# A change to a kernel

A Trainium2 kernel in Tile. Each change is traced through the code before it is run; then its result is given, and at the end why.

## The inputs

From the reference program:

~~~python
D_MODEL = 1024
BATCH = 1
SEQ = 512
DEPTH = 2
MLA_HEADS = 8
MLA_Q_LORA = 256
MLA_KV_LORA = 128
MLA_NOPE = 64
MLA_ROPE = 32
MLA_V = 64
MLA_WIDTH = MLA_HEADS * MLA_V
DIFF_HEADS = 4
DIFF_HEAD_DIM = 64
DIFF_WIDTH = DIFF_HEADS * 2 * DIFF_HEAD_DIM
DIFF_ROT = DIFF_HEAD_DIM // 4
ROPE_THETA = 500000.0
Q_BLOCK = 128
DEEPNORM_ALPHA = (2 * DEPTH) ** 0.25
DEEPNORM_BETA = (8 * DEPTH) ** -0.25
LN_EPS = 1e-5
RMS_EPS = 1e-6
IN_SPLITS = (MLA_Q_LORA, MLA_KV_LORA, MLA_ROPE, MLA_WIDTH,
             DIFF_WIDTH, DIFF_WIDTH, DIFF_WIDTH, DIFF_WIDTH, 2 * D_MODEL)
IN_COLS = sum(IN_SPLITS)
kernel_name = "hybrid_mla_diffattn_gated_deepnorm"
_drawn_inputs = setup_inputs
def setup_inputs(seed: int = 0) -> dict:
    key = jax.random.key(seed)
    ks = jax.random.split(key, 16)
    f32 = jnp.float32
    def nrm(k, shape, scale):
        return jax.random.normal(k, shape, f32) * scale
    return {
        "x": jax.random.normal(ks[0], (BATCH, SEQ, D_MODEL), f32),
        "w_in": nrm(ks[1], (DEPTH, D_MODEL, IN_COLS), D_MODEL ** -0.5),
        "g_q": 1.0 + nrm(ks[2], (DEPTH, MLA_Q_LORA), 0.02),
        "w_q_up": nrm(ks[3], (DEPTH, MLA_Q_LORA, MLA_HEADS * (MLA_NOPE + MLA_ROPE)), MLA_Q_LORA ** -0.5),
        "g_kv": 1.0 + nrm(ks[4], (DEPTH, MLA_KV_LORA), 0.02),
        "w_kv_up": nrm(ks[5], (DEPTH, MLA_KV_LORA, MLA_HEADS * (MLA_NOPE + MLA_V)), MLA_KV_LORA ** -0.5),
        "diff_lambda": nrm(ks[6], (DEPTH, 4, DIFF_HEAD_DIM), 0.1),
        "g_diff": 1.0 + nrm(ks[7], (DEPTH, 2 * DIFF_HEAD_DIM), 0.02),
        "w_branch_a": nrm(ks[8], (DEPTH, MLA_WIDTH, D_MODEL), MLA_WIDTH ** -0.5),
        "w_branch_b": nrm(ks[9], (DEPTH, DIFF_WIDTH, D_MODEL), DIFF_WIDTH ** -0.5),
        "b_merge": nrm(ks[10], (DEPTH, 2 * D_MODEL), 0.02),
        "w_out": nrm(ks[11], (DEPTH, D_MODEL, D_MODEL), D_MODEL ** -0.5 * DEEPNORM_BETA),
        "ln_gamma": 1.0 + nrm(ks[12], (DEPTH, D_MODEL), 0.02),
        "ln_beta": nrm(ks[13], (DEPTH, D_MODEL), 0.02),
    }
def setup_inputs(seed=0):
    import zlib
    import numpy as np
    out = dict(_drawn_inputs(seed))
    spreads = {}
    factors = {'g_q': 8.0,
     'w_q_up': 3.677,
     'g_kv': 8.0,
     'w_kv_up': 3.32,
     'diff_lambda': 3.052,
     'g_diff': 8.0,
     'w_branch_a': 3.306,
     'b_merge': 8.0}
    for name, (base, spread) in spreads.items():
        noise = np.random.default_rng([zlib.crc32(name.encode()), seed]).standard_normal(out[name].shape)
        drawn = base * np.exp(spread * noise) if base else spread * noise
        out[name] = __import__('jax').numpy.asarray(drawn.astype(out[name].dtype))
    for name, factor in factors.items():
        out[name] = (out[name] * factor).astype(out[name].dtype)
    return out
~~~

## The kernel

This version passes the check below.

~~~python
import math
from contextlib import ExitStack
import numpy as np
import concourse.bass as bass
import concourse.tile as tile
from concourse import mybir
from concourse.masks import make_identity
from concourse._compat import with_exitstack
F32 = mybir.dt.float32
F32R = mybir.dt.float32r
AF = mybir.ActivationFunctionType
ALU = mybir.AluOpType
AX = mybir.AxisListType
DEPTH = 2
DM = 1024
SEQ = 512
P = 128
NT = SEQ // P
KC = DM // P
EPS_RMS = 1e-6
EPS_DIFF = 1e-5
EPS_LN = 1e-5
ALPHA = (2 * DEPTH) ** 0.25
LAM_INIT = [0.8 - 0.6 * math.exp(-0.3 * l) for l in range(DEPTH)]
O_CQ, O_CKV, O_KR, O_GA, O_QD, O_KD, O_VD, O_GB, O_GT = (
    0, 256, 384, 416, 928, 1440, 1952, 2464, 2976)
SLOTS = (
    ["cq0", "cq1", "ckv", "kr", "ga0", "kvup", "qup0", "qup1"]
    + ["qd0", "kd0", "ga1", "qd1", "kd1", "ga2", "ga3"]
    + ["vd0", "gb0", "gtA0", "brA0", "gtA1", "vd1", "gb1", "qd2", "kd2", "gtA2", "brA1", "gtA3"]
    + ["vd2", "gb2", "qd3", "kd3", "gtA4", "brA2", "gtA5", "vd3", "gb3", "gtA6", "brA3", "gtA7"]
    + ["gtB0", "gtB1", "brB0", "gtB2", "gtB3", "brB1", "gtB4", "gtB5", "brB2", "gtB6", "gtB7", "brB3"]
    + [f"o{n}{k}" for n in range(4) for k in range(2)]
)
NS = len(SLOTS)
C_BM, C_GQ, C_GKV, C_GD, C_DL, NPRM = 0, 16, 18, 19, 20, 276
@with_exitstack
def hybrid_trunk(ctx: ExitStack, tc: tile.TileContext, x, xT, wts, prm, gb, tab, out):
    nc = tc.nc
    PSUM = bass.MemoryType.PSUM
    cst = ctx.enter_context(tc.tile_pool(name="cst", bufs=1))
    sb = ctx.enter_context(tc.tile_pool(name="sb", bufs=1))
    ps = ctx.enter_context(tc.tile_pool(name="ps", bufs=1, space=PSUM))
    dram = ctx.enter_context(tc.tile_pool(name="dram", bufs=1, space=bass.MemoryType.DRAM))
    uid = [0]
    def nm(s):
        uid[0] += 1
        return f"{s}_{uid[0]}"
    BUFS = dict(wr=2, wl=3, wh=4, qm=16, vs=8, lat=8, kv=4, y=8, tmp=4, p=8, pt=4, g=2)
    def t2(tag, dt=F32, w=512):
        return sb.tile([P, w], dt, tag=tag, name=nm(tag), bufs=BUFS[tag])
    def small(w, tag="sm", bufs=10):
        return sb.tile([P, w], F32, tag=f"{tag}{w}", name=nm(tag), bufs=bufs)
    PB = dict(acc=3, sc=2, tr=2, pv=1)
    def pt_(tag):
        return ps.tile([P, 512], F32, tag=tag, name=nm("ps" + tag), bufs=PB[tag])
    def fr(ap):
        return ap.bitcast(F32)
    ident = cst.tile([P, P], F32, name="ident")
    make_identity(nc, ident)
    ones = cst.tile([P, 1], F32, name="ones")
    nc.vector.memset(ones, 1.0)
    mhalf = cst.tile([P, 8], F32, name="mhalf")
    nc.vector.memset(mhalf, -0.5)
    xH = cst.tile([P, KC, SEQ], F32R, name="xH")
    xL = cst.tile([P, KC, SEQ], F32R, name="xL")
    tabs = cst.tile([P, 5, SEQ], F32, name="tabs")
    M_E, M_O, T_KR, T_COS, T_SIN = (tabs[:, i, :] for i in range(5))
    prms = cst.tile([P, DEPTH, NPRM], F32, name="prms")
    def load(src):
        raw = t2("wr", F32, 1024)
        nc.sync.dma_start(raw, src)
        return raw
    def slot(l, name):
        raw = load(wts[l, SLOTS.index(name)])
        hi, lo = t2("wh", F32R, 1024), t2("wl", F32R, 1024)
        nc.scalar.copy(hi, raw)
        nc.gpsimd.tensor_tensor(lo, raw, fr(hi), ALU.subtract)
        return hi, lo
    for i in range(KC // 2):
        raw = load(xT[:, i * 1024:(i + 1) * 1024])
        h = xH[:, 2 * i:2 * i + 2, :].rearrange("p a b -> p (a b)")
        nc.scalar.copy(h, raw)
        nc.vector.tensor_tensor(xL[:, 2 * i:2 * i + 2, :].rearrange("p a b -> p (a b)"),
                                raw, fr(h), ALU.subtract)
    nc.sync.dma_start(prms, prm)
    nc.sync.dma_start(tabs, tab)
    def mm3(o, lh, ll, rh, rl, start, stop):
        nc.tensor.matmul(o, lhsT=lh, rhs=rh, start=start, stop=False)
        nc.tensor.matmul(o, lhsT=lh, rhs=rl, start=False, stop=False)
        nc.tensor.matmul(o, lhsT=ll, rhs=rh, start=False, stop=stop)
    def proj(l, name, tag="acc"):
        hi, lo = slot(l, name)
        acc = pt_(tag)
        for k in range(KC):
            mm3(acc, hi[:, k * P:(k + 1) * P], lo[:, k * P:(k + 1) * P],
                xH[:, k, :], xL[:, k, :], k == 0, k == KC - 1)
        return acc
    def bcast(col):
        b = pt_("tr")
        for t in range(NT):
            nc.tensor.transpose(b[:, t * P:(t + 1) * P], col[:, t:t + 1].broadcast_to([P, P]), ident)
        return b
    def silu2(acc):
        th = t2("tmp")
        nc.scalar.activation(th, acc, AF.Tanh, scale=0.5)
        g = t2("g")
        nc.vector.scalar_tensor_tensor(g, th, 1.0, acc, ALU.add, ALU.mult)
        return g
    def split(full, tag, scale=None):
        h, lo = t2(tag, F32R), t2(tag, F32R)
        if scale is None:
            nc.scalar.copy(h, full)
            nc.vector.tensor_tensor(lo, full, fr(h), ALU.subtract)
        else:
            nc.scalar.mul(h, full, scale)
            nc.vector.scalar_tensor_tensor(lo, full, scale, fr(h), ALU.mult, ALU.subtract)
        return h, lo
    def soft(S, sums):
        m = small(1)
        nc.vector.tensor_reduce(m, S, axis=AX.X, op=ALU.max, negate=True)
        p = t2("p")
        nc.scalar.activation(p, S, AF.Exp, bias=m, scale=1.0, accum_out=sums)
        return p
    def keyT(pts, c):
        b = pt_("tr")
        for t in range(NT):
            nc.tensor.transpose(b[:, t * P:(t + 1) * P], pts[t][:, c * P:(c + 1) * P], ident)
        h, lo = t2("pt", F32R), t2("pt", F32R)
        nc.scalar.copy(h, b)
        nc.vector.tensor_tensor(lo, b, fr(h), ALU.subtract)
        return h, lo
    def layer(l):
        pr = prms[:, l, :]
        x1 = None
        prod = small(128, "dl", 1)
        dl = pr[:, C_DL:C_DL + 256].rearrange("p (a b c) -> p a b c", a=2, b=2)
        nc.vector.tensor_tensor(prod.rearrange("p (a c) -> p a c", a=2), dl[:, :, 0, :], dl[:, :, 1, :], ALU.mult)
        ex = small(2)
        nc.vector.tensor_reduce(ex, prod.rearrange("p (a c) -> p a c", a=2), axis=AX.X, op=ALU.add)
        nc.scalar.activation(ex, ex, AF.Exp)
        nlam = small(1, "nl", 2)
        nc.vector.scalar_tensor_tensor(nlam, ex[:, 1:2], -LAM_INIT[l], ex[:, 0:1], ALU.add, ALU.subtract)
        gsc = small(1, "gs", 2)
        nc.vector.tensor_scalar(gsc, pr[:, C_GD:C_GD + 1], 0.5 * (1.0 - LAM_INIT[l]), None, ALU.mult)
        bh = small(16, "bh", 2)
        nc.vector.tensor_scalar(bh, pr[:, C_BM:C_BM + 16], 0.5, None, ALU.mult)
        cg, sq = [], []
        for j, name in enumerate(("cq0", "cq1", "ckv")):
            acc = proj(l, name)
            c = t2("qm")
            col = C_GQ + j
            nc.scalar.activation(c, acc, AF.Copy, scale=pr[:, col:col + 1])
            s = t2("tmp")
            nc.scalar.activation(s, acc, AF.Square)
            cg.append(c)
            sq.append(s)
        acc = proj(l, "kr")
        krt = t2("tmp")
        nc.vector.tensor_tensor(krt, acc, T_KR, ALU.mult)
        ss = pt_("tr")
        for t in range(NT):
            tk = slice(t * P, (t + 1) * P)
            nc.tensor.matmul(ss[:, t:t + 1], lhsT=sq[0][:, tk], rhs=ones, start=True, stop=False)
            nc.tensor.matmul(ss[:, t:t + 1], lhsT=sq[1][:, tk], rhs=ones, start=False, stop=True)
            nc.tensor.matmul(ss[:, 4 + t:5 + t], lhsT=sq[2][:, tk], rhs=ones, start=True, stop=True)
        ms = small(8)
        nc.vector.tensor_scalar(ms[:, 0:4], ss[:, 0:4], 1.0 / 256, EPS_RMS, ALU.mult, ALU.add)
        nc.vector.tensor_scalar(ms[:, 4:8], ss[:, 4:8], 1.0 / 128, EPS_RMS, ALU.mult, ALU.add)
        rs = small(8)
        nc.gpsimd.tensor_tensor(rs, ms, mhalf, ALU.pow)
        bq = bcast(rs[:, 0:4])
        lat = []
        for j in range(2):
            nc.vector.tensor_tensor(cg[j], cg[j], bq, ALU.mult)
        bk = bcast(rs[:, 4:8])
        nc.vector.tensor_tensor(cg[2], cg[2], bk, ALU.mult)
        for j in (2, 0, 1):
            lat.append(split(cg[j], "lat"))
        ckv, cq = lat[0], lat[1:]
        KE = t2("kv", F32R), t2("kv", F32R)
        KO = t2("kv", F32R), t2("kv", F32R)
        krs = t2("tmp")
        nc.scalar.copy(krs[0:64], krt[64:128])
        nc.vector.tensor_tensor(krt[0:64], krt[0:64], krs[0:64], ALU.add)
        nc.scalar.copy(KO[0][0:64], krt[0:64])
        nc.vector.tensor_tensor(KO[1][0:64], krt[0:64], fr(KO[0][0:64]), ALU.subtract)
        for i in range(2):
            nc.scalar.copy(KE[i][64:128], fr(KO[i][0:64]))
        gate_acc = {}
        def gateA(c):
            gate_acc[c] = silu2(proj(l, f"ga{c}"))
        gateA(0)
        kvh, kvl = slot(l, "kvup")
        VS = []
        for t in range(NT):
            acc = pt_("acc")
            tk = slice(t * P, (t + 1) * P)
            mm3(acc, ckv[0][:, tk], ckv[1][:, tk], kvh[:, 512:1024], kvl[:, 512:1024], True, True)
            av = acc.rearrange("p (c e d) -> p c e d", e=2, d=64)
            for half in range(2):
                v = t2("vs", F32R)
                vv = v.rearrange("p (c e s d) -> p c e s d", e=2, s=2, d=64)
                a = av[:, 2 * half:2 * half + 2]
                for e in range(2):
                    nc.scalar.copy(vv[:, :, e, e, :], a[:, :, e, :])
                    nc.vector.tensor_tensor(vv[:, :, e, 1 - e, :], a[:, :, e, :], fr(vv[:, :, e, e, :]), ALU.subtract)
                VS.append(v)
        def keys(c):
            acc = pt_("acc")
            ck = slice(c * P, (c + 1) * P)
            mm3(acc, kvh[:, ck], kvl[:, ck], ckv[0], ckv[1], True, True)
            for e, K in enumerate((KE, KO)):
                r = slice(64 * e, 64 * e + 64)
                nc.scalar.copy(K[0][r], acc[r])
                nc.vector.tensor_tensor(K[1][r], acc[r], fr(K[0][r]), ALU.subtract)
        qup = [None, None]
        def query(h):
            if h % 4 == 0:
                qup[h // 4] = slot(l, f"qup{h // 4}")
            qh, ql = qup[h // 4]
            acc = pt_("acc")
            for k in range(2):
                o = ((h % 4) * 2 + k) * P
                mm3(acc, qh[:, o:o + P], ql[:, o:o + P], cq[k][0], cq[k][1], k == 0, k == 1)
            f = t2("tmp")
            nc.vector.tensor_tensor(f, acc, M_O if h % 2 else M_E, ALU.mult)
            return split(f, "qm")
        yA, yB, opair = [], [], [None, None]
        def mla_head(h, q):
            c, e = h // 2, h % 2
            KH, KL = KO if e else KE
            if e == 0:
                opair[0] = t2("tmp")
                opair[1] = small(8)
            sums = opair[1].rearrange("p (t e) -> p t e", e=2)
            pts = []
            for t in range(NT):
                S = pt_("sc")
                tk = slice(t * P, (t + 1) * P)
                mm3(S, q[0][:, tk], q[1][:, tk], KH, KL, True, True)
                pts.append(soft(S, sums[:, t, e:e + 1]))
            pv = pt_("pv")
            for kc in range(NT):
                ph, pl = keyT(pts, kc)
                v = VS[2 * kc + h // 4][:, (h % 4) * P:(h % 4 + 1) * P]
                nc.tensor.matmul(pv, lhsT=v, rhs=ph, start=kc == 0, stop=False)
                nc.tensor.matmul(pv, lhsT=v, rhs=pl, start=False, stop=kc == NT - 1)
            o = opair[0]
            a, b = slice(64 * e, 64 * e + 64), slice(64 - 64 * e, 128 - 64 * e)
            lo = t2("tmp")
            nc.scalar.copy(lo[a], pv[b])
            nc.vector.tensor_tensor(o[a], pv[a], lo[a], ALU.add)
            if e == 1:
                r = small(8)
                nc.vector.reciprocal(r, opair[1])
                rx = t2("tmp")
                nc.vector.tensor_scalar(rx.rearrange("p (a b) -> p a b", a=8),
                                        r.unsqueeze(2).broadcast_to([P, 8, 64]), 0.5, None, ALU.mult)
                b = pt_("tr")
                for t in range(NT):
                    nc.tensor.transpose(b[:, t * P:(t + 1) * P], rx[:, t * P:(t + 1) * P], ident)
                g = gate_acc.pop(c)
                nc.vector.tensor_tensor(g, g, b, ALU.mult)
                nc.gpsimd.tensor_tensor(o, o, g, ALU.mult)
                yA.append(split(o, "y"))
        mask = list(range(8, 16)) + list(range(8)) + list(range(16, 32))
        def rotary(acc):
            s = t2("tmp")
            nc.vector.stream_shuffle(s, acc, mask)
            nc.gpsimd.tensor_tensor(s, s, T_SIN, ALU.mult)
            f = t2("tmp")
            nc.vector.tensor_tensor(f, acc, T_COS, ALU.mult)
            nc.vector.tensor_tensor(f, f, s, ALU.add)
            return f
        A, B = slice(0, 64), slice(64, 128)
        def diff_q(h):
            f = rotary(proj(l, f"qd{h}"))
            TA, TB = t2("qm", F32R), t2("qm", F32R)
            nc.scalar.mul(TA[A], f[A], 0.125)
            nc.scalar.mul(TB[B], f[B], 0.125)
            nc.vector.scalar_tensor_tensor(TA[B], f[A], 0.125, fr(TA[A]), ALU.mult, ALU.subtract)
            nc.vector.scalar_tensor_tensor(TB[A], f[B], 0.125, fr(TB[B]), ALU.mult, ALU.subtract)
            return TA, TB
        def diff_k(h):
            f = rotary(proj(l, f"kd{h}"))
            KA, KB, KL = (t2("qm", F32R) for _ in range(3))
            nc.scalar.copy(KA[A], f[A])
            nc.scalar.copy(KB[B], f[B])
            nc.scalar.copy(KA[B], fr(KA[A]))
            nc.scalar.copy(KB[A], fr(KB[B]))
            nc.vector.tensor_tensor(KL[A], f[A], fr(KA[A]), ALU.subtract)
            nc.vector.tensor_tensor(KL[B], f[B], fr(KB[B]), ALU.subtract)
            return KA, KB, KL
        def diff_v(h):
            acc = proj(l, f"vd{h}")
            f = t2("tmp")
            nc.scalar.copy(f, acc)
            b = pt_("tr")
            for t in range(NT):
                nc.tensor.transpose(b[:, t * P:(t + 1) * P], f[:, t * P:(t + 1) * P], ident)
            h_, l_ = t2("kv", F32R), t2("kv", F32R)
            nc.scalar.copy(h_, b)
            nc.vector.tensor_tensor(l_, b, fr(h_), ALU.subtract)
            return h_, l_
        def diff_head(h, q, k, v, g):
            TA, TB = q
            KA, KB, KL = k
            s1, s2 = small(4), small(4)
            pts = []
            for t in range(NT):
                tk = slice(t * P, (t + 1) * P)
                S = pt_("sc")
                nc.tensor.matmul(S, lhsT=TA[:, tk], rhs=KA, start=True, stop=False)
                nc.tensor.matmul(S, lhsT=TA[A, tk], rhs=KL[A], start=False, stop=True)
                p1 = soft(S, s1[:, t:t + 1])
                S = pt_("sc")
                nc.tensor.matmul(S, lhsT=TB[:, tk], rhs=KB, start=True, stop=False)
                nc.tensor.matmul(S, lhsT=TB[B, tk], rhs=KL[B], start=False, stop=True)
                p2 = soft(S, s2[:, t:t + 1])
                cf = small(1)
                nc.vector.reciprocal(cf, s2[:, t:t + 1])
                nc.vector.scalar_tensor_tensor(cf, cf, nlam, s1[:, t:t + 1], ALU.mult, ALU.mult)
                nc.vector.scalar_tensor_tensor(p1, p2, cf, p1, ALU.mult, ALU.add)
                pts.append(p1)
            pv = pt_("pv")
            for kc in range(NT):
                ph, pl = keyT(pts, kc)
                kk = slice(kc * P, (kc + 1) * P)
                mm3(pv, v[0][:, kk], v[1][:, kk], ph, pl, kc == 0, kc == NT - 1)
            sq = t2("tmp")
            nc.scalar.activation(sq, pv, AF.Square)
            ss = pt_("tr")
            for t in range(NT):
                nc.tensor.matmul(ss[:, t:t + 1], lhsT=sq[:, t * P:(t + 1) * P], rhs=ones, start=True, stop=True)
            e = small(4)
            nc.vector.scalar_tensor_tensor(e, s1, EPS_DIFF, s1, ALU.mult, ALU.mult)
            nc.vector.scalar_tensor_tensor(e, ss[:, 0:4], 1.0 / 128, e, ALU.mult, ALU.add)
            r = small(4)
            nc.gpsimd.tensor_tensor(r, e, mhalf[:, 0:4], ALU.pow)
            b = bcast(r)
            nc.vector.scalar_tensor_tensor(g, b, gsc, g, ALU.mult, ALU.mult)
            y = t2("tmp")
            nc.vector.tensor_tensor(y, pv, g, ALU.mult)
            yB.append(split(y, "lat"))
        br = [None, None]
        def branch(which, c, ys):
            if c % 2 == 0:
                br[which] = slot(l, f"br{'AB'[which]}{c // 2}")
            bhh, bll = br[which]
            acc = pt_("acc")
            for k in range(4):
                o = ((c % 2) * 4 + k) * P
                mm3(acc, bhh[:, o:o + P], bll[:, o:o + P], ys[k][0], ys[k][1], k == 0, k == 3)
            return acc
        def gate(which, c):
            acc = proj(l, f"gt{'AB'[which]}{c}")
            th = t2("tmp")
            col = which * 8 + c
            nc.scalar.activation(th, acc, AF.Tanh, bias=bh[:, col:col + 1], scale=0.5)
            return th
        mA = []
        def mergeA(c, th):
            acc = branch(0, c, yA)
            m = t2("vs")
            nc.vector.scalar_tensor_tensor(m, th, 1.0, acc, ALU.add, ALU.mult)
            mA.append(m)
        keys(0)
        q = query(0)
        qd, kd, vd, gB = {}, {}, {}, {}
        fill = {
            0: [lambda: qd.setdefault(0, diff_q(0))],
            1: [lambda: kd.setdefault(0, diff_k(0)), lambda: gateA(1)],
            2: [],
            3: [lambda: qd.setdefault(1, diff_q(1))],
            4: [lambda: kd.setdefault(1, diff_k(1)), lambda: gateA(2)],
            5: [],
            6: [lambda: gateA(3)],
            7: [],
        }
        for h in range(8):
            nq = None
            mla_head(h, q)
            if h < 7:
                if h % 2 == 1:
                    keys((h + 1) // 2)
                nq = query(h + 1)
            for f in fill[h]:
                f()
            q = nq
        vd[0] = diff_v(0)
        gB[0] = silu2(proj(l, "gb0"))
        hold = {}
        dfill = {
            0: ["gA0", "mA0", "gA1", "mA1", "v1", "b1", "q2", "k2", "gA2", "mA2", "gA3", "mA3"],
            1: ["v2", "b2", "q3", "k3", "gA4", "mA4", "gA5", "mA5"],
            2: ["v3", "b3", "gA6", "mA6", "gA7", "mA7"],
            3: [],
        }
        for h in range(4):
            diff_head(h, qd[h], kd[h], vd[h], gB[h])
            for f in dfill[h]:
                i = int(f[-1])
                if f[0] == "g":
                    hold[i] = gate(0, i)
                elif f[0] == "m":
                    mergeA(i, hold.pop(i))
                elif f[0] == "v":
                    vd[i] = diff_v(i)
                elif f[0] == "b":
                    gB[i] = silu2(proj(l, f"gb{i}"))
                elif f[0] == "q":
                    qd[i] = diff_q(i)
                elif f[0] == "k":
                    kd[i] = diff_k(i)
        merged = []
        for c2 in range(4):
            ths = [gate(1, 2 * c2), gate(1, 2 * c2 + 1)]
            for i in range(2):
                c = 2 * c2 + i
                acc = branch(1, c, yB)
                th = ths[i]
                nc.vector.scalar_tensor_tensor(th, th, 1.0, acc, ALU.add, ALU.mult)
                nc.vector.tensor_tensor(th, th, mA[c], ALU.add)
                merged.append(split(th, "qm", 0.5))
        src = x if l == 0 else xs
        R = {}
        for n in range(2):
            for t in range(NT):
                R[t, n] = t2("y")
                nc.sync.dma_start(R[t, n], src[t * P:(t + 1) * P, n * 512:(n + 1) * 512])
        gbt = []
        for i in range(4):
            v = t2("p")
            nc.sync.dma_start(v, gb[l, :, i * 512:(i + 1) * 512])
            gbt.append(v)
        st = [small(12, "bn", 4) for _ in range(NT)]
        for n in range(4):
            ws = [slot(l, f"o{n}{k}") for k in range(2)]
            for t in range(NT):
                tk = slice(t * P, (t + 1) * P)
                acc = pt_("acc")[:, 0:256]
                for k in range(KC):
                    wh, wl = ws[k // 4]
                    o = (k % 4) * 256
                    mm3(acc, merged[k][0][:, tk], merged[k][1][:, tk],
                        wh[:, o:o + 256], wl[:, o:o + 256], k == 0, k == KC - 1)
                r = R[t, n // 2][:, (n % 2) * 256:(n % 2) * 256 + 256]
                nc.vector.scalar_tensor_tensor(r, r, ALPHA, acc, ALU.mult, ALU.add)
                if n % 2 == 1:
                    nc.vector.bn_stats(st[t][:, 3 * n - 3:3 * n + 3], R[t, n // 2])
                if n < 3:
                    continue
                mv = small(2)
                nc.vector.bn_aggr(mv, st[t])
                ve = small(1)
                nc.vector.tensor_scalar(ve, mv[:, 1:2], EPS_LN, None, ALU.add)
                rstd = small(1)
                nc.gpsimd.tensor_tensor(rstd, ve, mhalf[:, 0:1], ALU.pow)
                nmr = small(1)
                nc.vector.scalar_tensor_tensor(nmr, mv[:, 0:1], -1.0, rstd, ALU.mult, ALU.mult)
                for i in range(2):
                    r = R[t, i]
                    nc.scalar.activation(r, r, AF.Identity, bias=nmr, scale=rstd)
                    nc.vector.tensor_tensor(r, r, gbt[i], ALU.mult)
                    nc.gpsimd.tensor_tensor(r, r, gbt[2 + i], ALU.add)
                    dst = out if l == DEPTH - 1 else xs
                    nc.sync.dma_start(dst[tk, i * 512:(i + 1) * 512], r)
                    if l < DEPTH - 1:
                        b = pt_("tr")
                        for j in range(4):
                            nc.tensor.transpose(b[:, j * P:(j + 1) * P], r[:, j * P:(j + 1) * P], ident)
                        bv = b.rearrange("p (a b) -> p a b", a=4)
                        nc.scalar.copy(xH[:, 4 * i:4 * i + 4, tk], bv)
                        nc.vector.tensor_tensor(xL[:, 4 * i:4 * i + 4, tk], bv, fr(xH[:, 4 * i:4 * i + 4, tk]), ALU.subtract)
    xs = dram.tile([SEQ, DM], F32, name="x_scratch")
    for l in range(DEPTH):
        layer(l)
def _fm(w, cols):
    a = w[:, cols]
    k = w.shape[0] // P
    return a.reshape(k, P, -1).transpose(1, 0, 2)
def _pack(i, l):
    w_in, qu, kvu = i["w_in"][l], i["w_q_up"][l], i["w_kv_up"][l]
    r = np.arange
    kr = O_KR + r(32)
    krs = O_KR + np.concatenate([r(16, 32), r(16)])
    outs = []
    for s in SLOTS:
        c = int(s[-1]) if s[-1].isdigit() else 0
        if s.startswith("cq"):
            a = _fm(w_in, O_CQ + c * P + r(P))
        elif s == "ckv":
            a = _fm(w_in, O_CKV + r(P))
        elif s == "kr":
            a = _fm(w_in, np.concatenate([kr, kr, krs, krs]))
        elif s[:2] in ("ga", "qd", "kd", "vd", "gb"):
            o = dict(ga=O_GA, qd=O_QD, kd=O_KD, vd=O_VD, gb=O_GB)[s[:2]]
            a = _fm(w_in, o + c * P + r(P))
        elif s.startswith("gt"):
            a = _fm(w_in, O_GT + (DM if s[2] == "B" else 0) + c * P + r(P))
        elif s.startswith("qup"):
            hs = []
            for h in range(4 * c, 4 * c + 4):
                no, ro = h * 96 + r(64), h * 96 + 64 + r(32)
                sw = h * 96 + 64 + np.concatenate([r(16, 32), r(16)])
                hs.append(_fm(qu, np.concatenate([no, ro, sw] if h % 2 == 0 else [ro, sw, no])))
            a = np.stack(hs, 1)
        elif s == "kvup":
            no = np.concatenate([h * P + r(64) for h in range(8)])
            v = np.concatenate([h * P + 64 + r(64) for h in range(8)])
            a = kvu[:, np.concatenate([no, v])]
        elif s.startswith("br"):
            w = i["w_branch_a" if s[2] == "A" else "w_branch_b"][l]
            a = np.stack([_fm(w, (2 * c + cc) * P + r(P)) for cc in range(2)], 1)
        else:
            n = int(s[1])
            w = i["w_out"][l][4 * c * P:(4 * c + 4) * P]
            a = _fm(w, n * 256 + r(256))
        outs.append(a.reshape(P, 1024))
    return np.stack(outs)
def _tables():
    def cs(half):
        e = -np.arange(half, dtype=np.float32) / np.float32(half)
        inv = np.power(500000.0, e.astype(np.float64)).astype(np.float32)
        a = (np.arange(SEQ, dtype=np.float32)[:, None] * inv[None]).astype(np.float64)
        c, s = np.cos(a).T, np.sin(a).T
        return np.concatenate([c, c]), np.concatenate([-s, s])
    c32, s32 = cs(16)
    c16, s16 = cs(8)
    sc = 1.0 / math.sqrt(96)
    no = np.full((64, SEQ), sc)
    rp = np.concatenate([c32 * sc, s32 * sc])
    one, zero = np.ones((48, SEQ)), np.zeros((48, SEQ))
    t = [np.concatenate([no, rp]), np.concatenate([rp, no]),
         np.concatenate([c32, c32, s32, s32]),
         np.concatenate([c16, one, c16, one]), np.concatenate([s16, zero, s16, zero])]
    return np.stack(t, 1).astype(np.float32)
def _layout(i):
    i = {k: np.asarray(v) for k, v in i.items()}
    x = np.ascontiguousarray(i["x"][0])
    xT = x.T.reshape(KC, P, SEQ).transpose(1, 0, 2).reshape(P, KC * SEQ)
    prm = []
    for l in range(DEPTH):
        prm.append(np.concatenate([
            i["b_merge"][l].reshape(16, P).T, i["g_q"][l].reshape(2, P).T, i["g_kv"][l].reshape(1, P).T,
            i["g_diff"][l].reshape(1, P).T, np.broadcast_to(i["diff_lambda"][l].reshape(1, 256), (P, 256))], 1))
    gb = np.stack([np.broadcast_to(np.concatenate([i["ln_gamma"][l], i["ln_beta"][l]])[None], (P, 2 * DM))
                   for l in range(DEPTH)])
    a = dict(x=x, xT=xT, wts=np.stack([_pack(i, l) for l in range(DEPTH)]), prm=np.stack(prm, 1), gb=gb, tab=_tables())
    return {k: np.ascontiguousarray(v) for k, v in a.items()}
_INS = ["x", "xT", "wts", "prm", "gb", "tab"]
def _build(arrays):
    import concourse.bacc as _bacc
    nc = _bacc.Bacc("TRN2", target_bir_lowering=False, num_devices=1)
    args = [nc.dram_tensor(f"in_{n}_dram", arrays[n].shape, F32, kind="ExternalInput").ap() for n in _INS]
    args.append(nc.dram_tensor("out_0_dram", (SEQ, DM), F32, kind="ExternalOutput").ap())
    with tile.TileContext(nc) as tc:
        hybrid_trunk(tc, *args)
    return nc
def kernel(**inputs):
    from concourse.bass_utils import run_bass_kernel_spmd as _run
    arrays = _layout(inputs)
    nc = _build(arrays)
    r = _run(nc, [{f"in_{n}_dram": arrays[n] for n in _INS}], core_ids=[0])
    return r.results[0]["out_0_dram"].reshape(1, SEQ, DM)
~~~

## The check

Each version is built for the chip and then run in the instruction-level simulator with its race detector on. The run must end, and the outputs must be finite and agree with the reference within bounds. A version can fail by a data race, a semaphore race, a deadlock, NaN or inf, wrong values, a read of memory that it has not written, or a refusal by the build. The simulator fills memory that was never written with NaN and refuses most reads of bytes that still belong to an earlier tile. Tile gives a tile its slot at its first write; tiles of one tag take their slots in the order in which the code first writes them, while other ready work may be reordered; a deadlock over slots is found when the kernel is built. The race detector takes semaphore waits and drains, with what follows from them, as order. Queue order serves between TensorE's matmuls and transposes, except in the row-tile case below; on another engine it does not order a compute instruction's write after an earlier compute instruction's read, whatever the distance. It also counts as data races, when nothing orders them, two engines on one PSUM bank and 32-partition quadrant, reads included; two matmuls from different row tiles of one tiling mode into one bank and quadrant; and two Pool instructions in which different Q7 cores both read or both write the same 16 partitions, the cores being counted from each operand's start partition. A wait on an engine's compute instruction covers its earlier compute instructions. Most reads of SBUF or PSUM bytes last written under another tensor's name are refused, padding included.

## Change 1, to the kernel above

~~~diff
--- before.py
+++ after.py
@@ -20,6 +20,7 @@
 EPS_RMS = 1e-6
 EPS_DIFF = 1e-5
 EPS_LN = 1e-5
+MLA_SCALE = 1.0 / math.sqrt(96)
 ALPHA = (2 * DEPTH) ** 0.25
 LAM_INIT = [0.8 - 0.6 * math.exp(-0.3 * l) for l in range(DEPTH)]
 O_CQ, O_CKV, O_KR, O_GA, O_QD, O_KD, O_VD, O_GB, O_GT = (
@@ -27,8 +28,8 @@
 SLOTS = (
     ["cq0", "cq1", "ckv", "kr", "ga0", "kvup", "qup0", "qup1"]
     + ["qd0", "kd0", "ga1", "qd1", "kd1", "ga2", "ga3"]
-    + ["vd0", "gb0", "gtA0", "brA0", "gtA1", "vd1", "gb1", "qd2", "kd2", "gtA2", "brA1", "gtA3"]
-    + ["vd2", "gb2", "qd3", "kd3", "gtA4", "brA2", "gtA5", "vd3", "gb3", "gtA6", "brA3", "gtA7"]
+    + ["vd00", "vd01", "gb0", "gtA0", "brA0", "gtA1", "gb1", "qd2", "kd2", "gtA2", "brA1", "gtA3"]
+    + ["vd10", "vd11", "gb2", "qd3", "kd3", "gtA4", "brA2", "gtA5", "gb3", "gtA6", "brA3", "gtA7"]
     + ["gtB0", "gtB1", "brB0", "gtB2", "gtB3", "brB1", "gtB4", "gtB5", "brB2", "gtB6", "gtB7", "brB3"]
     + [f"o{n}{k}" for n in range(4) for k in range(2)]
 )
@@ -46,7 +47,7 @@
     def nm(s):
         uid[0] += 1
         return f"{s}_{uid[0]}"
-    BUFS = dict(wr=2, wl=3, wh=4, qm=16, vs=8, lat=8, kv=4, y=8, tmp=4, p=8, pt=4, g=2)
+    BUFS = dict(wr=2, wl=3, wh=3, qm=16, vs=8, lat=8, kv=8, y=8, tmp=4, p=8, pt=4, g=2)
     def t2(tag, dt=F32, w=512):
         return sb.tile([P, w], dt, tag=tag, name=nm(tag), bufs=BUFS[tag])
     def small(w, tag="sm", bufs=10):
@@ -64,8 +65,8 @@
     nc.vector.memset(mhalf, -0.5)
     xH = cst.tile([P, KC, SEQ], F32R, name="xH")
     xL = cst.tile([P, KC, SEQ], F32R, name="xL")
-    tabs = cst.tile([P, 5, SEQ], F32, name="tabs")
-    M_E, M_O, T_KR, T_COS, T_SIN = (tabs[:, i, :] for i in range(5))
+    tabs = cst.tile([P, 3, SEQ], F32, name="tabs")
+    T_MLA, T_COS, T_SIN = (tabs[:, i, :] for i in range(3))
     prms = cst.tile([P, DEPTH, NPRM], F32, name="prms")
     def load(src):
         raw = t2("wr", F32, 1024)
@@ -77,14 +78,11 @@
         nc.scalar.copy(hi, raw)
         nc.gpsimd.tensor_tensor(lo, raw, fr(hi), ALU.subtract)
         return hi, lo
-    for i in range(KC // 2):
-        raw = load(xT[:, i * 1024:(i + 1) * 1024])
-        h = xH[:, 2 * i:2 * i + 2, :].rearrange("p a b -> p (a b)")
-        nc.scalar.copy(h, raw)
-        nc.vector.tensor_tensor(xL[:, 2 * i:2 * i + 2, :].rearrange("p a b -> p (a b)"),
-                                raw, fr(h), ALU.subtract)
-    nc.sync.dma_start(prms, prm)
-    nc.sync.dma_start(tabs, tab)
+    def load_x(k):
+        raw = t2("p")
+        nc.sync.dma_start(raw, xT[:, k * SEQ:(k + 1) * SEQ])
+        nc.scalar.copy(xH[:, k, :], raw)
+        nc.vector.tensor_tensor(xL[:, k, :], raw, fr(xH[:, k, :]), ALU.subtract)
     def mm3(o, lh, ll, rh, rl, start, stop):
         nc.tensor.matmul(o, lhsT=lh, rhs=rh, start=start, stop=False)
         nc.tensor.matmul(o, lhsT=lh, rhs=rl, start=False, stop=False)
@@ -96,6 +94,25 @@
             mm3(acc, hi[:, k * P:(k + 1) * P], lo[:, k * P:(k + 1) * P],
                 xH[:, k, :], xL[:, k, :], k == 0, k == KC - 1)
         return acc
+    def first(l, names):
+        if l == 0:
+            nc.sync.dma_start(prms, prm)
+            ws = []
+            for i, n in enumerate(names):
+                ws.append(slot(l, n))
+                for k in range(3 * i, min(3 * i + 3, KC)):
+                    load_x(k)
+            nc.sync.dma_start(tabs, tab)
+        else:
+            ws = [slot(l, n) for n in names]
+        accs = [pt_("acc") for _ in names]
+        for hf in ((0, 512),) if l == 0 else ((0, 256), (256, 512)):
+            tk = slice(*hf)
+            for acc, (hi, lo) in zip(accs, ws):
+                for k in range(KC):
+                    mm3(acc[:, tk], hi[:, k * P:(k + 1) * P], lo[:, k * P:(k + 1) * P],
+                        xH[:, k, tk], xL[:, k, tk], k == 0, k == KC - 1)
+        return accs
     def bcast(col):
         b = pt_("tr")
         for t in range(NT):
@@ -132,6 +149,7 @@
         return h, lo
     def layer(l):
         pr = prms[:, l, :]
+        A, B = slice(0, 64), slice(64, 128)
         x1 = None
         prod = small(128, "dl", 1)
         dl = pr[:, C_DL:C_DL + 256].rearrange("p (a b c) -> p a b c", a=2, b=2)
@@ -146,8 +164,8 @@
         bh = small(16, "bh", 2)
         nc.vector.tensor_scalar(bh, pr[:, C_BM:C_BM + 16], 0.5, None, ALU.mult)
         cg, sq = [], []
-        for j, name in enumerate(("cq0", "cq1", "ckv")):
-            acc = proj(l, name)
+        accs = first(l, ("cq0", "cq1", "ckv"))
+        for j, acc in enumerate(accs):
             c = t2("qm")
             col = C_GQ + j
             nc.scalar.activation(c, acc, AF.Copy, scale=pr[:, col:col + 1])
@@ -157,7 +175,7 @@
             sq.append(s)
         acc = proj(l, "kr")
         krt = t2("tmp")
-        nc.vector.tensor_tensor(krt, acc, T_KR, ALU.mult)
+        nc.vector.tensor_tensor(krt[64:128], acc[64:128], T_MLA[64:128], ALU.mult)
         ss = pt_("tr")
         for t in range(NT):
             tk = slice(t * P, (t + 1) * P)
@@ -181,12 +199,14 @@
         KE = t2("kv", F32R), t2("kv", F32R)
         KO = t2("kv", F32R), t2("kv", F32R)
         krs = t2("tmp")
-        nc.scalar.copy(krs[0:64], krt[64:128])
-        nc.vector.tensor_tensor(krt[0:64], krt[0:64], krs[0:64], ALU.add)
-        nc.scalar.copy(KO[0][0:64], krt[0:64])
-        nc.vector.tensor_tensor(KO[1][0:64], krt[0:64], fr(KO[0][0:64]), ALU.subtract)
+        r1, r2, r12 = slice(64, 96), slice(96, 128), slice(64, 128)
+        nc.scalar.copy(krs[r1], krt[r2])
+        nc.vector.tensor_tensor(krt[r1], krt[r1], krs[r1], ALU.add)
+        nc.scalar.mul(KE[0][r1], krt[r1], MLA_SCALE)
+        nc.vector.scalar_tensor_tensor(KE[1][r1], krt[r1], MLA_SCALE, fr(KE[0][r1]), ALU.mult, ALU.subtract)
         for i in range(2):
-            nc.scalar.copy(KE[i][64:128], fr(KO[i][0:64]))
+            nc.scalar.copy(KE[i][r2], fr(KE[i][r1]))
+            nc.scalar.copy(KO[i][r12], fr(KE[i][r12]))
         gate_acc = {}
         def gateA(c):
             gate_acc[c] = silu2(proj(l, f"ga{c}"))
@@ -212,8 +232,8 @@
             mm3(acc, kvh[:, ck], kvl[:, ck], ckv[0], ckv[1], True, True)
             for e, K in enumerate((KE, KO)):
                 r = slice(64 * e, 64 * e + 64)
-                nc.scalar.copy(K[0][r], acc[r])
-                nc.vector.tensor_tensor(K[1][r], acc[r], fr(K[0][r]), ALU.subtract)
+                nc.scalar.mul(K[0][A], acc[r], MLA_SCALE)
+                nc.vector.scalar_tensor_tensor(K[1][A], acc[r], MLA_SCALE, fr(K[0][A]), ALU.mult, ALU.subtract)
         qup = [None, None]
         def query(h):
             if h % 4 == 0:
@@ -224,7 +244,7 @@
                 o = ((h % 4) * 2 + k) * P
                 mm3(acc, qh[:, o:o + P], ql[:, o:o + P], cq[k][0], cq[k][1], k == 0, k == 1)
             f = t2("tmp")
-            nc.vector.tensor_tensor(f, acc, M_O if h % 2 else M_E, ALU.mult)
+            nc.vector.tensor_tensor(f, acc, T_MLA, ALU.mult)
             return split(f, "qm")
         yA, yB, opair = [], [], [None, None]
         def mla_head(h, q):
@@ -273,7 +293,6 @@
             nc.vector.tensor_tensor(f, acc, T_COS, ALU.mult)
             nc.vector.tensor_tensor(f, f, s, ALU.add)
             return f
-        A, B = slice(0, 64), slice(64, 128)
         def diff_q(h):
             f = rotary(proj(l, f"qd{h}"))
             TA, TB = t2("qm", F32R), t2("qm", F32R)
@@ -284,39 +303,42 @@
             return TA, TB
         def diff_k(h):
             f = rotary(proj(l, f"kd{h}"))
-            KA, KB, KL = (t2("qm", F32R) for _ in range(3))
+            KA, KB, KLA, KLB = (t2("qm", F32R) for _ in range(4))
             nc.scalar.copy(KA[A], f[A])
             nc.scalar.copy(KB[B], f[B])
-            nc.scalar.copy(KA[B], fr(KA[A]))
-            nc.scalar.copy(KB[A], fr(KB[B]))
-            nc.vector.tensor_tensor(KL[A], f[A], fr(KA[A]), ALU.subtract)
-            nc.vector.tensor_tensor(KL[B], f[B], fr(KB[B]), ALU.subtract)
-            return KA, KB, KL
-        def diff_v(h):
-            acc = proj(l, f"vd{h}")
-            f = t2("tmp")
-            nc.scalar.copy(f, acc)
-            b = pt_("tr")
-            for t in range(NT):
-                nc.tensor.transpose(b[:, t * P:(t + 1) * P], f[:, t * P:(t + 1) * P], ident)
-            h_, l_ = t2("kv", F32R), t2("kv", F32R)
-            nc.scalar.copy(h_, b)
-            nc.vector.tensor_tensor(l_, b, fr(h_), ALU.subtract)
-            return h_, l_
+            nc.vector.tensor_tensor(KLA[A], f[A], fr(KA[A]), ALU.subtract)
+            nc.vector.tensor_tensor(KLB[B], f[B], fr(KB[B]), ALU.subtract)
+            for x in (KA, KLA):
+                nc.scalar.copy(x[B], fr(x[A]))
+            for x in (KB, KLB):
+                nc.scalar.copy(x[A], fr(x[B]))
+            return KA, KLA, KB, KLB
+        def diff_v(c):
+            ws = [slot(l, f"vd{c}{i}") for i in range(2)]
+            out = []
+            for hf in range(2):
+                acc = pt_("acc")
+                for i in range(2):
+                    tk = slice((2 * hf + i) * P, (2 * hf + i + 1) * P)
+                    for k in range(KC):
+                        o = (k % 4) * 256
+                        mm3(acc[:, i * 256:(i + 1) * 256], xH[:, k, tk], xL[:, k, tk],
+                            ws[k // 4][0][:, o:o + 256], ws[k // 4][1][:, o:o + 256], k == 0, k == KC - 1)
+                out.append(split(acc, "kv"))
+            return out
         def diff_head(h, q, k, v, g):
             TA, TB = q
-            KA, KB, KL = k
             s1, s2 = small(4), small(4)
             pts = []
             for t in range(NT):
                 tk = slice(t * P, (t + 1) * P)
                 S = pt_("sc")
-                nc.tensor.matmul(S, lhsT=TA[:, tk], rhs=KA, start=True, stop=False)
-                nc.tensor.matmul(S, lhsT=TA[A, tk], rhs=KL[A], start=False, stop=True)
+                nc.tensor.matmul(S, lhsT=TA[:, tk], rhs=k[0], start=True, stop=False)
+                nc.tensor.matmul(S, lhsT=TA[:, tk], rhs=k[1], start=False, stop=True)
                 p1 = soft(S, s1[:, t:t + 1])
                 S = pt_("sc")
-                nc.tensor.matmul(S, lhsT=TB[:, tk], rhs=KB, start=True, stop=False)
-                nc.tensor.matmul(S, lhsT=TB[B, tk], rhs=KL[B], start=False, stop=True)
+                nc.tensor.matmul(S, lhsT=TB[:, tk], rhs=k[2], start=True, stop=False)
+                nc.tensor.matmul(S, lhsT=TB[:, tk], rhs=k[3], start=False, stop=True)
                 p2 = soft(S, s2[:, t:t + 1])
                 cf = small(1)
                 nc.vector.reciprocal(cf, s2[:, t:t + 1])
@@ -326,8 +348,9 @@
             pv = pt_("pv")
             for kc in range(NT):
                 ph, pl = keyT(pts, kc)
-                kk = slice(kc * P, (kc + 1) * P)
-                mm3(pv, v[0][:, kk], v[1][:, kk], ph, pl, kc == 0, kc == NT - 1)
+                o = (kc % 2) * 256 + (h % 2) * P
+                vh, vl = v[kc // 2]
+                mm3(pv, vh[:, o:o + P], vl[:, o:o + P], ph, pl, kc == 0, kc == NT - 1)
             sq = t2("tmp")
             nc.scalar.activation(sq, pv, AF.Square)
             ss = pt_("tr")
@@ -392,13 +415,13 @@
         gB[0] = silu2(proj(l, "gb0"))
         hold = {}
         dfill = {
-            0: ["gA0", "mA0", "gA1", "mA1", "v1", "b1", "q2", "k2", "gA2", "mA2", "gA3", "mA3"],
-            1: ["v2", "b2", "q3", "k3", "gA4", "mA4", "gA5", "mA5"],
-            2: ["v3", "b3", "gA6", "mA6", "gA7", "mA7"],
+            0: ["gA0", "mA0", "gA1", "mA1", "b1", "q2", "k2", "gA2", "mA2", "gA3", "mA3"],
+            1: ["v1", "b2", "q3", "k3", "gA4", "mA4", "gA5", "mA5"],
+            2: ["b3", "gA6", "mA6", "gA7", "mA7"],
             3: [],
         }
         for h in range(4):
-            diff_head(h, qd[h], kd[h], vd[h], gB[h])
+            diff_head(h, qd[h], kd[h], vd[h // 2], gB[h])
             for f in dfill[h]:
                 i = int(f[-1])
                 if f[0] == "g":
@@ -493,9 +516,11 @@
         elif s == "ckv":
             a = _fm(w_in, O_CKV + r(P))
         elif s == "kr":
-            a = _fm(w_in, np.concatenate([kr, kr, krs, krs]))
-        elif s[:2] in ("ga", "qd", "kd", "vd", "gb"):
-            o = dict(ga=O_GA, qd=O_QD, kd=O_KD, vd=O_VD, gb=O_GB)[s[:2]]
+            a = _fm(w_in, np.concatenate([kr, krs, kr, krs]))
+        elif s.startswith("vd"):
+            a = _fm(w_in, O_VD + int(s[2]) * 256 + r(256))[:, 4 * c:4 * c + 4]
+        elif s[:2] in ("ga", "qd", "kd", "gb"):
+            o = dict(ga=O_GA, qd=O_QD, kd=O_KD, gb=O_GB)[s[:2]]
             a = _fm(w_in, o + c * P + r(P))
         elif s.startswith("gt"):
             a = _fm(w_in, O_GT + (DM if s[2] == "B" else 0) + c * P + r(P))
@@ -504,7 +529,7 @@
             for h in range(4 * c, 4 * c + 4):
                 no, ro = h * 96 + r(64), h * 96 + 64 + r(32)
                 sw = h * 96 + 64 + np.concatenate([r(16, 32), r(16)])
-                hs.append(_fm(qu, np.concatenate([no, ro, sw] if h % 2 == 0 else [ro, sw, no])))
+                hs.append(_fm(qu, np.concatenate([no, ro, sw])))
             a = np.stack(hs, 1)
         elif s == "kvup":
             no = np.concatenate([h * P + r(64) for h in range(8)])
@@ -528,12 +553,8 @@
         return np.concatenate([c, c]), np.concatenate([-s, s])
     c32, s32 = cs(16)
     c16, s16 = cs(8)
-    sc = 1.0 / math.sqrt(96)
-    no = np.full((64, SEQ), sc)
-    rp = np.concatenate([c32 * sc, s32 * sc])
     one, zero = np.ones((48, SEQ)), np.zeros((48, SEQ))
-    t = [np.concatenate([no, rp]), np.concatenate([rp, no]),
-         np.concatenate([c32, c32, s32, s32]),
+    t = [np.concatenate([np.ones((64, SEQ)), c32, s32]),
          np.concatenate([c16, one, c16, one]), np.concatenate([s16, zero, s16, zero])]
     return np.stack(t, 1).astype(np.float32)
 def _layout(i):
~~~

### Trace

Step 1. The diff in order.
- `MLA_SCALE` is a new Python constant.
- `SLOTS`: four `vd` entries become `vd00`, `vd01`, `vd10`, `vd11`, so NS is unchanged.
- `BUFS`: `wh` 4 to 3, `kv` 4 to 8.
- `tabs` goes from 5 to 3 planes; `T_MLA` replaces `M_E`, `M_O`, `T_KR`.
- The prologue loop filling `xH`/`xL` and the DMAs of `prms` and `tabs` are removed; `load_x` (tag `p`) is added.
- `first` is added: it holds the `prms` and `tabs` DMAs, three weight slots, the x loads and three `acc` banks.
- `layer`: `A, B` move up; the cq/ckv projections come from `first`.
- `krt`, `KE`, `KO`, `keys` and `query` use a common layout with rope in partitions 64 to 127.
- `diff_k` makes four tiles; `diff_v` projects straight into token layout; `diff_head`, `dfill`, `_pack` and `_tables` follow.

Step 2. Space. `wh` loses one tile of 1024 fp32, which is 4096 bytes per partition. `kv` gains four of 2048, which is 8192. `tabs` loses two planes of 2048, which is 4096. The net growth is 0 bytes.

Step 3. `wh=3`. Does anything hold three `wh` tiles and need a fourth? `first` takes three `hi` and three `lo` tiles, and its matmuls come after. During the heads, `kvup` and one `qup` are held while one projection runs, which makes three. `wl` already had three tiles with the same holders. `diff_v(0)` takes two after `query(7)`, when `kvup` and `qup1` are finished. "v1" now opens `dfill[1]`, after `mA3` has finished `brA1`. The `o` slots go two at a time. No cycle of slots appears.

Step 4. `kv=8` and `qm=16`. `KE` and `KO` take 4 `kv` tiles, and `vd[0]` takes 2 halves times 2, which is 4. "v1" takes 4 more after the MLA heads have released `KE`/`KO`. For `qm`, the query pairs current and next are 4, `qd0` and `qd1` are 4, and `kd0` and `kd1` are 8, giving 16. The `cg` tiles were last read by `split(cg[j], "lat")` earlier. Head 0 releases 6 before `q2` and `k2` want 6. This closes.

Step 5. The `prms` move. The removed line is `nc.sync.dma_start(prms, prm)`, which stood before the layers. The question is who now writes `prms` before its first read. The only remaining writer is in `first`, under `if l == 0:`. The call is `accs = first(l, ("cq0", "cq1", "ckv"))`, placed after `cg, sq = [], []`.

Run `layer(0)` from its top. `pr = prms[:, l, :]` is only a view. `dl = pr[:, C_DL:C_DL + 256]...` is a view of columns 20 to 275. Then `nc.vector.tensor_tensor(prod.rearrange(...), dl[:, :, 0, :], dl[:, :, 1, :], ALU.mult)` is issued: this reads `prms`. At that point no instruction in the program has written that tile. `ident`, `ones` and `mhalf` are the only `cst` tiles written so far.

Further reads precede the call too: `gsc` reads `pr[:, C_GD:C_GD + 1]` (column 19), and `bh` reads `pr[:, C_BM:C_BM + 16]` (columns 0 to 15). All three come before `first` traces the DMA.

Step 6. Can a reordering save this? Dependencies are traced in program order from each tile's accesses. A read traced before a write gives the write a write-after-read edge, so the DMA is held behind the reads and cannot be moved ahead of them to satisfy them. Moreover a tile gets its slot at its first write, and at the read `prms` has none. The fault therefore exists on every schedule, whether the builder or the simulator reports it. If the read did run, the bytes would hold NaN fill, and `ex`, `nlam`, `gsc` and `bh` would carry it.

Step 7. `tabs` gets the same question. Its DMA is in `first` too, but its first reader is `nc.vector.tensor_tensor(krt[64:128], acc[64:128], T_MLA[64:128], ALU.mult)`, after the `kr` projection and so after `first` returns. `xH` and `xL` are filled by `load_x` for k = 0..2, 3..5 and 6..7, all before the matmul loop. These close.

Step 8. The rope keys. Only `krt[64:128]` is written, and the reads use `r1` and `r2` inside it. `krs[r1]` is written from `krt[r2]` and read at `r1`. `KE[0][r1]` is scaled and its remainder goes to `KE[1][r1]`; `r2` copies `r1`, and `KO[i][r12]` copies all 64 rows. `keys` fills rows 0 to 63, so all 128 partitions are written. `kr` packing `[kr, krs, kr, krs]` puts kr at 64 to 95 and krs at 96 to 127, matching the c32 and s32 halves of `T_MLA`. Two-input VectorE instructions here have both SBUF inputs in one quadrant; `keys` pairs a PSUM input with SBUF.

The scores: query rows 64 to 95 hold rope times cos, rows 96 to 127 swapped rope times sin, against the same rotated key. The scale is now on the key side only, applied once.

Step 9. PSUM groups. In `diff_v`, columns 0 to 255 finish all 24 matmuls before columns 256 to 511 start. The Trainium skill's PSUM page says that `first_mm` clears bits over the bank and not data, so the finished half stays. In `first` at layer 1 each bank's first half likewise ends before its second half begins. V indexing `o = (kc % 2) * 256 + (h % 2) * P` with `v[kc // 2]` and `vd[h // 2]` agrees with the slot packing.

Step 10. Weighing. Slots, space, layouts and banks hold. The `prms` read in `layer(0)` ahead of its only writer is certain on every schedule and is met almost at the start. The forecast is failure by a read of never-written memory; NaN is the alternative label for the same event if the reader is allowed to run.

Verdict before the run: it reads memory that it has not written, or goes out of bounds (chance of passing: 3 in 100).

### Result

The version read memory that it had not written, or went out of bounds.

~~~text
RuntimeError: Attempt to read data for sbuf tensor prms_78 (id: 12) accessed memory that's uninitialized
~~~

## Trying a fix

Step 5 found this fault: the tile `prms_78` in the message is `prms`, read as uninitialized because the `prod`, `gsc` and `bh` instructions precede the DMA inside `first`. A repair must write `prms` before its first read in `layer(0)`; issuing the DMA beside the allocation also keeps it ahead of the weight loads.

~~~diff
--- before.py
+++ after.py
@@ -69,4 +69,5 @@
     T_MLA, T_COS, T_SIN = (tabs[:, i, :] for i in range(3))
     prms = cst.tile([P, DEPTH, NPRM], F32, name="prms")
+    nc.sync.dma_start(prms, prm)
     def load(src):
         raw = t2("wr", F32, 1024)
@@ -97,5 +98,4 @@
     def first(l, names):
         if l == 0:
-            nc.sync.dma_start(prms, prm)
             ws = []
             for i, n in enumerate(names):
~~~

The single DMA now precedes every read of `prms` in both layers, so those reads wait for it. `prms` is its own tile with one buffer, so no slot count or space total changes. `tabs` is still written in `first` before its first reader. The remaining risk is a second fault hidden by the early stop: the new rope layout, the `vd` packing or the two-half groups in one bank. Each agrees on recount, so a pass is likely. Chance of passing: 91 in 100.

The patched version passed the check.

The pass confirms that `prms` is written before its first read and that no second fault stood behind it in this check; the patched version was not run on a chip. The patch cures the fault. It gives up only the placing of the `prms` DMA inside `first`. Calling `first` ahead of `prod`, `gsc` and `bh` would be another place to mend. The two hunks were run only together.

## Why change 1 failed

The rule comes from the check: bytes must be written before they are read, and Tile derives its dependencies from the accesses as traced, so a later DMA can only be ordered behind earlier reads. In the first kernel the prologue DMA, traced before `layer(0)`, protected these reads.

A chip would be harmed: nothing brings the parameters in before those reads, so layer 0's lambda factor, diff gain and gate biases would come from leftover SBUF bytes (not run).

The trace in hindsight. The forecast was right, and for the real cause. Step 5 decided it by asking who writes `prms` once the prologue line is gone. Step 6 left open whether the builder or the simulator reports the fault and what a read that ran would carry; the error shows that the read was refused and not carried on as NaN. Recounted: growth of 8192 against savings of 4096 + 4096 gives 0; `qm` 4 + 4 + 8 is 16; `vd[0]` takes 4; 8 times 3 is 24 matmuls. The conclusions of steps 3, 4, 7, 8 and 9 are supported by the patched version, which keeps those lines and passes. No second fault was named, and none showed.

To carry over. When a change moves a load out of a prologue into a helper, list every read of the loaded tile and check that each is traced after the load itself, including small set-up reads at the top of the caller; a read inside the helper is sound if it follows the load there.
